# A change to a kernel

A Trainium2 kernel in Tile. Each change is traced through the code before it is run; then its result is given, and at the end why.

## The inputs

From the reference program:

~~~python
D_MODEL = 1024
BATCH = 1
SEQ = 512
DEPTH = 1
DEC_BATCH = 1
DEC_SEQ = 2048
PAST_LEN = 128
POOL_WINDOWS = (2, 4, 8, 16)
POOL_GROUPS = len(POOL_WINDOWS)
POOL_WIDTH = D_MODEL // 2
POOL_GROUP_DIM = POOL_WIDTH // POOL_GROUPS
N_HEADS = 8
QK_NOPE_DIM = 64
QK_ROPE_DIM = 32
QK_HEAD_DIM = QK_NOPE_DIM + QK_ROPE_DIM
V_HEAD_DIM = 64
Q_LORA_RANK = 256
KV_LORA_RANK = 128
ATTN_WIDTH = N_HEADS * V_HEAD_DIM
MIX_WIDTH = POOL_WIDTH + ATTN_WIDTH
IN_PROJ_WIDTH = POOL_WIDTH + Q_LORA_RANK + KV_LORA_RANK + QK_ROPE_DIM
Q_BLOCK = 128
ROPE_THETA = 10000.0
D_FF = 2816
CONV_WIDTH = 3
EPS = 1e-6
kernel_name = 'hymba_pool_mla_convffn_encoder'
_drawn_inputs = setup_inputs
def setup_inputs(seed: int = 0) -> dict:
    key = jax.random.key(seed)
    ks = jax.random.split(key, 20)
    f32 = jnp.float32
    def normal(k, shape, scale):
        return jax.random.normal(k, shape, f32) * scale
    def gain(k, shape):
        return 1.0 + 0.02 * jax.random.normal(k, shape, f32)
    return {
        'x_prompt': normal(ks[0], (BATCH, SEQ, D_MODEL), 1.0),
        'x_sample': normal(ks[1], (DEC_BATCH, DEC_SEQ, D_MODEL), 1.0),
        'norm_mix_g': gain(ks[2], (DEPTH, D_MODEL)),
        'w_in': normal(ks[3], (DEPTH, D_MODEL, IN_PROJ_WIDTH), D_MODEL ** -0.5),
        'q_norm_g': gain(ks[4], (DEPTH, Q_LORA_RANK)),
        'w_uq': normal(ks[5], (DEPTH, Q_LORA_RANK, N_HEADS * QK_HEAD_DIM), Q_LORA_RANK ** -0.5),
        'kv_norm_g': gain(ks[6], (DEPTH, KV_LORA_RANK)),
        'w_ukv': normal(ks[7], (DEPTH, KV_LORA_RANK, N_HEADS * (QK_NOPE_DIM + V_HEAD_DIM)), KV_LORA_RANK ** -0.5),
        'w_pool': normal(ks[8], (DEPTH, POOL_GROUPS, POOL_GROUP_DIM, POOL_GROUP_DIM), POOL_GROUP_DIM ** -0.5),
        'pool_scale': gain(ks[9], (DEPTH, POOL_WIDTH)),
        'w_out': normal(ks[10], (DEPTH, MIX_WIDTH, D_MODEL), MIX_WIDTH ** -0.5),
        'norm_ffn_g': gain(ks[11], (DEPTH, D_MODEL)),
        'w_up': normal(ks[12], (DEPTH, D_MODEL, 2 * D_FF), D_MODEL ** -0.5),
        'conv_w': normal(ks[13], (DEPTH, CONV_WIDTH, 2 * D_FF), CONV_WIDTH ** -0.5),
        'conv_b': normal(ks[14], (DEPTH, 2 * D_FF), 0.02),
        'w_down': normal(ks[15], (DEPTH, D_FF, D_MODEL), D_FF ** -0.5),
        'final_norm_g': gain(ks[16], (D_MODEL,)),
    }
def setup_inputs(seed=0):
    import zlib
    import numpy as np
    out = dict(_drawn_inputs(seed))
    spreads = {}
    factors = {'norm_mix_g': 4.712,
     'q_norm_g': 8.0,
     'kv_norm_g': 8.0,
     'pool_scale': 4.962,
     'norm_ffn_g': 13.149,
     'conv_b': 13.503,
     'final_norm_g': 8.164}
    for name, (base, spread) in spreads.items():
        noise = np.random.default_rng([zlib.crc32(name.encode()), seed]).standard_normal(out[name].shape)
        drawn = base * np.exp(spread * noise) if base else spread * noise
        out[name] = jnp.asarray(drawn.astype(out[name].dtype))
    for name, factor in factors.items():
        out[name] = (out[name] * factor).astype(out[name].dtype)
    return out
~~~

## The kernel

This version passes the check below. Parts that the changes do not touch are left out, as marked.

~~~python
import math
from contextlib import ExitStack
import numpy as np
import concourse.bass as bass
import concourse.tile as tile
from concourse import bass_isa, mybir
from concourse.masks import make_identity
from concourse._compat import with_exitstack
F16 = mybir.dt.float16
F32 = mybir.dt.float32
F32R = mybir.dt.float32r
I32 = mybir.dt.int32
AF = mybir.ActivationFunctionType
ALU = mybir.AluOpType
AX = mybir.AxisListType
PSUM = bass.MemoryType.PSUM
DRAM = bass.MemoryType.DRAM
P = 128
D = 1024
KT = D // P
POOL_W = 512
# ... lines 22 to 35 left out
LN_SHIFT = math.log(2.0 ** 14)
SCORE_SCALE = 1.0 / math.sqrt(QKD)
VW = 130
# ... lines 39 to 41 left out
def encoder(ctx, tc, ins, outs, seq_names=("x_prompt", "x_sample")):
# ... lines 43 to 46 left out
    for name, out in zip(seq_names, outs):
        s = ins[name].shape[1]
        seqs.append(dict(x=ins[name][0], y=out[0], S=s, base=base, name=name))
        base += s
    NTOK = base
    DFF = ins["w_down"].shape[1]
    NF = DFF // P
    cpool = ctx.enter_context(tc.tile_pool(name="const", bufs=1))
    dram = ctx.enter_context(tc.tile_pool(name="dram", bufs=1, space=DRAM))
    def tp(name, bufs, side="left", **kw):
        return tc.tile_pool(name=name, bufs=bufs, side=side, reuse_waits="tile", **kw)
    def small(shape, name, dt=F32, p=cpool, **kw):
        return p.tile(shape, dt, name=name, **kw)
    ident = small([P, P], "ident")
# ... lines 61 to 69 stand in the diff
        n_scale[0] += 1
        i = n_scale[0]
        if p is cpool:
            tags = [f"p2c{i}", f"p2s{i}", f"p2i{i}"]
        else:
            tags = ["p2c", f"p2s{n}", f"p2i{n}"]
        c = p.tile([P, n], F32, name=f"p2c{i}", tag=tags[0], bufs=bufs)
        s = p.tile([P, n], F32, name=f"p2s{i}", tag=tags[1], bufs=bufs)
        inv = p.tile([P, n], F32, name=f"p2i{i}", tag=tags[2], bufs=bufs)
        dve.tensor_scalar(out=c, in0=m, scalar1=1e-30, scalar2=1e30, op0=ALU.max, op1=ALU.min)
        dve.tensor_scalar(out=c.bitcast(I32), in0=c.bitcast(I32), scalar1=0x7F800000, scalar2=None,
                          op0=ALU.bitwise_and)
        dve.tensor_scalar(out=inv, in0=c, scalar1=pow2(1 - k), scalar2=None, op0=ALU.mult)
        dve.reciprocal(s, inv)
# ... lines 84 to 91 left out
    def recip(name, a, k=1.0, p=cpool):
        o = p.tile(list(a.shape), F32, name=name)
        if k != 1.0:
            dve.tensor_scalar(out=o, in0=a, scalar1=1.0 / k, scalar2=None, op0=ALU.mult)
            dve.reciprocal(o, o)
        else:
            dve.reciprocal(o, a)
        return o
    def split(hi, lo, src, scale=1.0):
        splits((hi, lo, src, scale))
    def splits(*parts):
        for hi, _, src, scale in parts:
            if isinstance(scale, float):
                act.activation(hi, src, AF.Copy, scale=scale)
            else:
                act.activation(hi, src, AF.Identity, scale=scale)
        for hi, lo, src, scale in parts:
            if isinstance(scale, float) and scale == 1.0:
                dve.tensor_tensor(out=lo, in0=src, in1=hi, op=ALU.subtract)
            else:
                dve.scalar_tensor_tensor(out=lo, in0=src, scalar=scale, in1=hi, op0=ALU.mult, op1=ALU.subtract)
    def scale_in_place(src, scale):
        dve.tensor_scalar(out=src, in0=src, scalar1=scale, scalar2=None, op0=ALU.mult)
    def split_by_pool(hi, lo, src, scale):
        if scale is not None:
            scale_in_place(src, scale)
        act.activation(hi, src, AF.Copy)
        pool.tensor_tensor(out=lo, in0=src, in1=hi, op=ALU.subtract)
    def rsqrt_steps(p, t, name):
        n = t.shape[-1]
        r = p.tile([P, n], F32, name=f"r_{name}", tag=f"rs_r{n}")
        pool.tensor_tensor(out=r, in0=t, in1=neg_half[:, :n], op=ALU.pow)
        yield r
# ... lines 125 to 128 left out
        yield r
# ... lines 130 to 154 left out
    def load_head(s, h):
        S = s["S"]
        i = 0 if s is seqs[0] else 1
# ... lines 158 to 167 left out
    gT = small([P, 23], "gT")
    ctab = small([P, 4, 2 * NF], "ctab")
    chunks = []
    for s in seqs:
        n = s["S"] // CT
        for c in range(n):
            chunks.append(dict(s=s, c=c, a0=c * CT, last=c == n - 1, id=f"{s['name'][2]}{c}"))
    NC = len(chunks)
    with tp("wA", 1) as wA, tp("pA", 2) as pA, tc.manual_schedule():
# ... lines 177 to 182 left out
        gs = small([P, 19], "gs")
        edge = wA.tile([P, 4, 2 * HALO], F32, name="edge")
        def load_x(k):
# ... lines 186 to 189 left out
            ch["xt"] = pA.tile([P, NT, D], F32, name=f"x_{ch['id']}", tag="xt")
# ... lines 191 to 198 left out
        def norm_sq(p, src, name, xn, steps=None):
            ssq = p.tile([P, NT], F32, name=f"ssq_{name}", tag="ssq")
            for t in range(NT):
                if steps:
                    next(steps)
                if xn is src:
# ... lines 205 to 207 left out
                act.activation(junk, src[:, t, :], AF.Square, accum_out=ssq[:, t:t + 1])
# ... lines 209 to 212 left out
        def norm_steps(p, src, name, xn, ssq, by_act=False):
            dve.tensor_scalar(out=ssq, in0=ssq, scalar1=1.0 / D, scalar2=EPS, op0=ALU.mult, op1=ALU.add)
            steps = rsqrt_steps(p, ssq, name)
            yield next(steps)
            r = next(steps)
            if by_act:
                dve.tensor_scalar(out=r, in0=r, scalar1=1024.0, scalar2=None, op0=ALU.mult)
                for t in range(NT):
                    act.activation(xn[:, t, :], src[:, t, :], AF.Identity, scale=r[:, t:t + 1])
# ... lines 222 to 227 left out
        def norm_T(ps, xn, hT, name, kp, g0):
            tpt = ps.tile([P, 2, CT], F32, name=f"tp_{name}{kp}", tag="mm" if ps is psM else "tp")
            for j in range(2):
                k = 2 * kp + j
                for t in range(NT):
                    pe.transpose(tpt[:, j, t * P:(t + 1) * P], xn[:, t, k * P:(k + 1) * P], ident)
# ... lines 234 to 240 left out
        raw = rawS_cm.enter_context(tp("rawS", 1, "right"))
# ... lines 242 to 245 left out
        w_uq_r = raw.tile([P, 2, H * QKD], F32, name="w_uq_r")
        w_ukv_r = raw.tile([P, H, 2, 64], F32, name="w_ukv_r")
        w_pl_r = raw.tile([P, 4, P], F32, name="w_pl_r")
        grow = raw.tile([23, P], F32, name="grow")
        crow = raw.tile([2 * NF, 4, P], F32, name="crow")
        am = raw.tile([P, 16], F32, name="am")
        amp = raw.tile([P, 8], F32, name="amp")
        amr = small([P, 16], "amr")
# ... lines 254 to 275 left out
        def amax(col, src, axis=AX.X, dst=None):
            d = am if dst is None else dst
            dve.tensor_reduce(d[:, col:col + 1], src, axis=axis, op=ALU.max, apply_absolute_value=True)
        def all_max(a, b):
            pool.partition_all_reduce(amr[:, a:b], am[:, a:b], channels=P, reduce_op=bass_isa.ReduceOp.max)
        gps = psL.tile([P, LATW], F32, name="gps", tag="lat")
        pe.transpose(gps[:, :23], grow, ident[:23, :23])
# ... lines 283 to 289 left out
        def w_lat_max(k):
            amax(k, w_lat_r[:, 2 * k:2 * k + 2, :], AX.XY, dst=amp)
# ... lines 292 to 316 left out
        def splits_lat():
            for kp in range(4):
# ... lines 319 to 321 left out
                if kp in (2, 3):
                    yield
# ... lines 324 to 329 left out
        amax(4, w_up_r[:, 0:2, :], AX.XY, dst=amp)
        for _ in rows:
            pass
        amax(5, w_up_r[:, 2:4, :], AX.XY, dst=amp)
        rawL_cm.close()
        def lat(k, ts, hook=None):
# ... lines 336 to 341 left out
            for t in ts:
# ... lines 343 to 346 left out
                ch["lps"].append(lp)
# ... lines 348 to 354 left out
            for t in ts:
                lp = ch["lps"][t]
                for j, (c0, c1) in enumerate(((0, QL), (QL, QL + KVL))):
                    junk = pA.tile([P, D], F32, name=f"junkl_{ch['id']}{t}{j}", tag="junk", bufs=1)
                    act.activation(junk[:, c0:c1], lp[:, c0:c1], AF.Square,
# ... lines 360 to 362 left out
        def lat_norm(k):
# ... lines 364 to 370 left out
            for t in range(NT):
                lp = ch["lps"][t]
                act.activation(latn[:, t, 0:QL], lp[:, 0:QL], AF.Identity, scale=r2[:, 2 * t:2 * t + 1])
                act.activation(latn[:, t, QL:QL + KVL], lp[:, QL:QL + KVL], AF.Identity,
                               scale=r2[:, 2 * t + 1:2 * t + 2])
# ... lines 376 to 384 left out
            pool.tensor_tensor(out=krr[:, :, 0:16], in0=krr[:, :, 0:16], in1=kt_[:, :, 0:16], op=ALU.subtract)
            pool.tensor_tensor(out=krr[:, :, 16:32], in0=krr[:, :, 16:32], in1=kt_[:, :, 16:32], op=ALU.add)
            ch["krr"] = krr
        def split_up(a, b):
            for k in range(a, b):
                hi, lo = (w_in_s[:, k, i, 0:POOL_W] for i in range(2))
                if k % 2:
                    split_by_pool(hi, lo, w_up_r[:, k, :], None)
                else:
                    split(hi, lo, w_up_r[:, k, :], swu[:, 0:1])
# ... lines 395 to 398 left out
        for k in range(2, 4):
            amax(4 + k, w_up_r[:, 2 * k:2 * k + 2, :], AX.XY, dst=amp)
# ... lines 401 to 408 left out
        for k in range(4):
            pe.transpose(cps[:, k, :], crow[:, k, :], ident[:2 * NF, :2 * NF])
# ... lines 411 to 415 left out
        uzc = small([P, NT, 2], "uzc")
        uzo = small([P, NT, 2], "uzo")
# ... lines 418 to 427 left out
        def upool(k, m):
# ... lines 429 to 442 left out
            if j == 1:
                act.activation(u[:, 2 * mp:2 * mp + 2, HALO:HALO + CT], ups, AF.Copy, scale=pow2(-21))
        def lat_T(k, part):
            ch = chunks[k]
            id_, latn, s, a0 = ch["id"], ch["latn"], ch["s"], ch["a0"]
            if part == 0:
                ch["lT"] = pA2.tile([P, 3, 2, CT], F16, name=f"lT_{id_}", tag="lT", bufs=2)
            lT = ch["lT"]
            t_ = psA.tile([P, 2, CT], F32, name=f"tl_{id_}{part}", tag="tp")
            if part == 0:
                for j in range(2):
                    for t in range(NT):
                        pe.transpose(t_[:, j, t * P:(t + 1) * P], latn[:, t, j * P:(j + 1) * P], ident)
# ... lines 456 to 458 left out
            for t in range(NT):
                pe.transpose(t_[:, 0, t * P:(t + 1) * P], latn[:, t, QL:QL + KVL], ident)
                pe.transpose(t_[:RD, 1, t * P:(t + 1) * P], ch["krr"][:, t, :], ident)
# ... lines 462 to 464 left out
        def keys_values(k, part):
            ch = chunks[k]
            id_, lT, s, a0 = ch["id"], ch["lT"], ch["s"], ch["a0"]
            if part == 0:
# ... lines 469 to 485 left out
        def queries(k):
# ... lines 487 to 503 left out
            dve.tensor_tensor(out=qa, in0=qps, in1=ch["rc"][:, 0:1, :].to_broadcast([P, 2, CT]), op=ALU.mult)
# ... lines 505 to 514 left out
        def pool_sums(k, u, eng):
            ch = chunks[k]
            c, last, id_ = ch["c"], ch["last"], ch["id"]
            W = CT + 2 * HALO
            bufs_ = [pA2.tile([P, 4, W], F32, name=f"s{id_}_{j}", tag=f"s{j}", bufs=1) for j in range(2)]
            cur, lo, hi = u, 0, W
            for lev in range(4):
                nxt = bufs_[lev % 2]
                if lev == 0:
                    lo += 1
                    x, y = cur[:, lev:, lo - 1:hi - 1], cur[:, lev:, lo:hi]
                else:
                    d = 2 ** (lev - 1)
                    lo, hi = lo + d, hi - d
                    x, y = cur[:, lev:, lo - d:hi - d], cur[:, lev:, lo + d:hi + d]
                eng.tensor_tensor(out=nxt[:, lev:, lo:hi], in0=x, in1=y, op=ALU.add)
                cur = nxt
                yield
            mid = slice(HALO, HALO + CT)
            es = []
            for cond, a, e in ((c == 0, 0, 0), (last, CT - HALO, HALO)):
                if cond:
                    for j in range(2):
# ... lines 538 to 540 left out
                        es.append((j, a, tmp))
            for g, w in enumerate(WINDOWS):
                sm = bufs_[g % 2][:, g, mid]
                dve.scalar_tensor_tensor(out=sm, in0=sm, scalar=1.0 / w, in1=u[:, g, mid],
                                         op0=ALU.mult, op1=ALU.subtract)
                yield
            for j, a, tmp in es:
                dve.tensor_tensor(out=bufs_[j][:, j::2, HALO + a:2 * HALO + a], in0=tmp,
                                  in1=u[:, j::2, HALO + a:2 * HALO + a], op=ALU.subtract)
            pls = pA2.tile([P, 2, 4, CT], F16, name=f"pls_{id_}", tag="pls", bufs=1)
            ch["pls"] = pls
            for j in range(2):
                split(pls[:, 0, j::2, :], pls[:, 1, j::2, :], bufs_[j][:, j::2, mid])
                yield
# ... lines 555 to 566 left out
        def halo(k):
# ... lines 568 to 571 left out
            else:
# ... lines 573 to 575 left out
                to_sum.append(k - 1)
            if ch["last"]:
                dve.memset(u[:, :, CT + HALO:CT + 2 * HALO], 0.0)
                to_sum.append(k)
        to_sum, to_mix = [], []
        cur_sum = [None]
        def sums(n=99):
            for _ in range(n):
                if cur_sum[0] is None:
# ... lines 585 to 589 left out
                if next(g, 1) == 1:
                    cur_sum[0] = None
                    to_mix.append(x)
# ... lines 593 to 599 left out
        amax(6, w_ukv_r[:, :, 0, :], AX.XY)
        amax(7, w_ukv_r[:, :, 1, :], AX.XY)
        amax(8, uq_v[:, :, :, 0:ND], AX.XYZ)
        amax(9, uq_v[:, :, :, ND:QKD], AX.XYZ)
        amax(10, w_pl_r, AX.XY)
# ... lines 605 to 611 left out
        qm = small([P, 1], "qm")
# ... lines 613 to 623 left out
        def split_uq(k):
            src = uq_v[:, k]
            hi, lo = (w_uq_s[:, k, i, :] for i in range(2))
            split(v(hi, 0, 512, ND), v(lo, 0, 512, ND), src[:, :, 0:ND], swq[:, 0:1])
            splits(*((v(hi, c, c + P, HR), v(lo, c, c + P, HR), src[:, :, r:r + HR], swqb[:, 0:1])
# ... lines 629 to 665 left out
        cs = recip("cs", qk_f, SCORE_SCALE)
        iswp = recip("iswp", swp)
        rho = small([P, 4], "rho")
# ... lines 669 to 717 left out
        lat_T(k, 1)
        keys_values(k - 1, 1)
        sums(4)
        sums()
        keys_values(k, 0)
        keys_values(k, 1)
        queries(k)
        mix()
        psA_cm.close()
    wC = out_ctx.enter_context(tp("wC", 1))
    w_o = wC.tile([P, 9, D], F32, name="w_o")
    iswo = wC.tile([P, 1], F32, name="iswo")
# ... lines 730 to 736 stand in the diff
            nc.sync.dma_start(w_o[:, m + 1, :], wo[:, m, :])
            yield
        for m in range(8):
            f = rho[:, m:m + 1] if m < 4 else ikv[:, 0:1]
            dve.tensor_copy(f2[:, m:m + 1], f)
            yield
            for hf in range(2):
                dve.tensor_reduce(am2[:, 2 * m + hf:2 * m + hf + 1], w_o[:, m + 1, hf * 512:hf * 512 + 512], axis=AX.X,
                                  op=ALU.max, apply_absolute_value=True)
                yield
            am_ = am2[:, 2 * m:2 * m + 2]
# ... lines 748 to 756 stand in the diff
        yield
        for m in range(2):
            yield from split_w_out(m, 4)
    def split_w_out(m, n=2):
        w = D // n
        for j in range(n):
            c = slice(j * w, j * w + w)
            split(w_o_part(m, 0)[:, c], w_o_part(m, 1)[:, c], w_o[:, m + 1, c], f2[:, m:m + 1])
            yield
    pCa = out_ctx.enter_context(tp("pCa", 2))
    psS_cm = ExitStack()
    psS = psS_cm.enter_context(tp("psS", 6, space=PSUM))
# ... lines 769 to 777 left out
    def c_oT(k, mp, n=2, ps=None):
# ... lines 779 to 785 left out
        if ps is None:
            ps = psY.tile([P, 2, CT], F32, name=f"tpo_{id_}{mp}", tag="tp")
        m0 = mp * n
        for j in range(n):
            for t in range(NT):
                pe.transpose(ps[:, j, t * P:(t + 1) * P], ch["ot"][:, t, (m0 + j) * P:(m0 + j + 1) * P], ident)
        split(mat[:, 0, m0:m0 + n, :], mat[:, 1, m0:m0 + n, :], ps)
    def c_mm(ch, t, nn, m, ps):
        for i, (a, b) in enumerate(THREE):
            pe.matmul(ps, ch["mpt" if m < 4 else "mat"][:, a, m % 4, t * P:(t + 1) * P],
                      w_o_part(m, b)[:, nn * 512:(nn + 1) * 512],
                      start=m == 0 and i == 0, stop=m == 7 and i == 2)
    with tp("pB", 2) as pB, tp("psX", 1, "right", space=PSUM) as psX, \
         tp("psT", 1, "right", space=PSUM) as psT, tc.manual_schedule():
        kq[1] = pB
        ones_f = pB.tile([P, 256], F32, name="ones_f", tag="mr2")
        dve.memset(ones_f, 1.0)
        ones2 = pB.tile([P, P], F32R, name="ones2", bufs=1)
# ... lines 804 to 809 stand in the diff
            nkt = S // P
            nq = min(2, nkt) if nkt <= 4 else 1
            w = nq * P
            assert nkt * w <= 2048
            n = 512 // w
            banks = [(t, min(t + n, nkt)) for t in range(0, nkt, n)]
            ne = min(3, len(banks))
            for h in range(H):
                for q0 in range(0, S, w):
                    units.append(dict(s=s, h=h, q0=q0, nq=nq, w=w, nkt=nkt, banks=banks, early=range(ne),
                                      late=range(ne, len(banks)), first=q0 == 0, st={}))
        heads = [(s, h) for s in seqs for h in range(H)]
        state = {}
        nbank = [0]
        def bank(name):
            nbank[0] += 1
            return (psS if nbank[0] % 7 else psT).tile([P, 512], F32, name=name, tag="st")
        def st_scores(i, b):
            u = units[i]
            s, h, w = u["s"], u["h"], u["w"]
            if u["first"] and b == 0:
                j = [x for x in range(len(heads)) if heads[x][0] is s and heads[x][1] == h][0]
# ... lines 832 to 834 left out
            st = u["st"][b] = bank(f"st_{i}_{b}")
            t0, t1 = u["banks"][b]
            for t in range(t0, t1):
                for n, (x, y) in enumerate(THREE):
                    pe.matmul(st[:, (t - t0) * w:(t - t0 + 1) * w], kt[:, x, t * P:(t + 1) * P],
                              qt[:, y, u["q0"]:u["q0"] + w], start=n == 0 and t == t0, stop=n == 2,
                              skip_group_check=True)
        def st_max(i, b):
            u = units[i]
            w = u["w"]
            t0, t1 = u["banks"][b]
            st = u["st"][b]
            if t1 - t0 == 4:
                if b == 0:
                    u["mx3"] = pB.tile([P, P, 3], F32, name=f"mx3_{i}", tag="mx3")
                if b == 3:
                    u["mx2"] = pB.tile([P, P], F32, name=f"mx2_{i}", tag="mx2")
                dve.tensor_reduce(u["mx2"] if b == 3 else u["mx3"][:, :, b], st.rearrange("p (t q) -> p q t", q=w),
                                  axis=AX.X, op=ALU.max)
            elif b:
                for t in range(2):
                    dve.tensor_tensor(out=u["mx"][:, :w], in0=st[:, t * w:(t + 1) * w], in1=u["mx"][:, :w], op=ALU.max)
            else:
                u["mx"] = pB.tile([P, 256], F32, name=f"mx_{i}", tag="mx")
                dve.tensor_reduce(u["mx"][:, :w], st[:, :(t1 - t0) * w].rearrange("p (t q) -> p q t", q=w), axis=AX.X,
                                  op=ALU.max)
        def st_fold(i):
            u = units[i]
# ... lines 863 to 883 stand in the diff
            nq = u["nq"]
            mc = pB.tile([P, 2], F32, name=f"mc_{i}", tag="mc")
            m = mc[:, 0:nq]
            dve.tensor_reduce(m, u["xp"].rearrange("p (j k) -> p j k", j=nq), axis=AX.X, op=ALU.max)
            hi, lo = p3[:, 0:nq, :, 0], p3[:, 0:nq, :, 1]
            mb = m.rearrange("p (j o) -> p j o", o=1).to_broadcast([P, nq, 4])
# ... lines 890 to 905 stand in the diff
            w = u["w"]
            t0, t1 = u["banks"][b]
            n = t1 - t0
            r = slice(32 * b, 32 * b + 2)
            pe.matmul(u["st"][b][:, :n * w].rearrange("p (t q) -> p t q", q=w), ones2[r, :],
                      u["mr"][r, :w].rearrange("p (o q) -> p o q", o=1).to_broadcast([2, n, w]), start=False,
                      stop=True, skip_group_check=True, tile_position=(32 * b, 0))
        def cols(u, b):
            t0, t1 = u["banks"][b]
            return slice(t0 * u["w"], t1 * u["w"])
        def st_exp(i, b):
            u = units[i]
# ... lines 918 to 934 stand in the diff
        def st_lo(i, b):
            u = units[i]
            c = cols(u, b)
            pool.tensor_tensor(out=u["pl"][:, c], in0=u["pf"][:, c], in1=u["ph"][:, c], op=ALU.subtract)
        def st_pv(i, part):
# ... lines 940 to 946 stand in the diff
            jobs = [(j, t) for j in range(nq) for t in range(nkt)]
            n = len(jobs)
            parts = PARTS
            for j, t in jobs[parts[part] * n // 16:parts[part + 1] * n // 16]:
                c0 = t * w + j * P
                pe.matmul(op[:, j, 0:129], u["ph"][:, c0:c0 + P], V[:, k0 + t, h, 0:129], start=t == 0, stop=False)
                pe.matmul(op[:, j, 64:129], u["pl"][:, c0:c0 + P], V[:, k0 + t, h, 64:129], start=False,
                          stop=t == nkt - 1)
        def st_out(i):
            u = units[i]
            s, h, nq, op = u["s"], u["h"], u["nq"], u["op"]
            qi = u["q0"] // P
            grp = qi // 4
            key = ("t", s["base"], h, grp)
            if key not in state:
                state[key] = pB.tile([P, 4, VW], F32, name=f"t_{i}", tag="tacc")
            tt = state[key]
            act.activation(tt[:, qi % 4:qi % 4 + nq, 0:129], op[:, 0:nq, 0:129], AF.Copy)
            if (qi + nq) % 4 == 0 or (qi + nq) * P == s["S"]:
                n = qi % 4 + nq
                pool.tensor_tensor(out=tt[:, :n, 64:128], in0=tt[:, :n, 64:128], in1=tt[:, :n, 0:64], op=ALU.add)
        def st_out2(i):
            u = units[i]
            s, h, nq = u["s"], u["h"], u["nq"]
            qi = u["q0"] // P
            grp = qi // 4
            tt = state["t", s["base"], h, grp]
            if (qi + nq) % 4 == 0 or (qi + nq) * P == s["S"]:
                n = qi % 4 + nq
                ri = pB.tile([P, 4], F32, name=f"ri_{i}", tag="ri")
                dve.reciprocal(ri[:, :n], tt[:, :n, 128])
                okey = ("o", s["base"], h // 2, grp)
                if h % 2 == 0:
                    state[okey] = pB.tile([P, 4, P], F32, name=f"o_{i}", tag="opair", bufs=5)
                ot = state[okey]
                b0 = (h % 2) * 64
                dve.tensor_tensor(out=ot[:, :n, b0:b0 + 64], in0=tt[:, :n, 64:128],
                                   in1=ri[:, :n].rearrange("p (n o) -> p n o", o=1).to_broadcast([P, n, 64]), op=ALU.mult)
                if h % 2 == 1:
                    r0 = grp * 512
# ... lines 987 to 995 stand in the diff
                if (t, nn) not in ps_first:
                    ps_first[t, nn] = psS.tile([P, 512], F32, name=f"ps_C0{t}{nn}", tag="st")
                c_mm(chunks[0], t, nn, m, ps_first[t, nn])
        def run(fn, k, *a):
            if 0 <= k < NU:
                fn(k, *a)
        def some(fn, k, bs):
            if 0 <= k < NU:
                for b in bs:
                    if b < len(units[k]["banks"]):
                        fn(k, b)
# ... lines 1007 to 1029 stand in the diff
            l3=lambda i: some(st_lo, i, [3]),
# ... lines 1031 to 1043 stand in the diff
            for x in order.split():
                step[x](i)
            if i >= NU // 4 and i % 4 in (0, 1):
                next(prep, None)
            if i == NU - 8:
                for _ in prep:
                    pass
# ... lines 1051 to 1072 stand in the diff
    ups, downs = [x[0] for x in blocks], [x[1] for x in blocks]
    CMAX = 512
    BMAX = max(sum(n for _, _, n in b) for b in downs)
    NCH = max(len(b) for b in ups + downs)
    NTM = CMAX // P
    PIECES = [(p0, min(8, NF - p0)) for p0 in range(0, NF, 8)]
    w_up = ins["w_up"][0].rearrange("(k p) f -> p k f", p=P)
    w_dn = ins["w_down"][0].rearrange("(f p) d -> p f d", p=P)
    ffn_ctx = ExitStack()
    pW = ffn_ctx.enter_context(tp("pW", 3, "right"))
    pE = ffn_ctx.enter_context(tp("pE", 2, "right"))
    pH = ffn_ctx.enter_context(tp("pH", NCH, "right"))
# ... lines 1085 to 1096 left out
    def load_h2(bi, ci):
# ... lines 1098 to 1107 left out
        h2.append((t.rearrange("p (k r) t -> p k r t", r=2)[:, :, :, a - a0:hi - a0], hi - a, a == 0, last))
# ... lines 1109 to 1113 left out
    def load_up(bi, f):
        raws = []
        for side in range(2):
            col = f + side * NF
            wr = pW.tile([P, KT, P], F32, name=f"wr_{bi}_{f}_{side}", tag="wr")
            nc.sync.dma_start(wr, w_up[:, :, col * P:(col + 1) * P])
            raws.append(wr)
# ... lines 1121 to 1123 left out
    def prep_up(bi, f, raws, ws):
        if bi == 0:
            am = pE.tile([P, 2], F32, name=f"wam_{f}", tag="wam")
            for side, wr in enumerate(raws):
                dve.tensor_reduce(am[:, side:side + 1], wr, axis=AX.XY, op=ALU.max, apply_absolute_value=True)
            ar = pE.tile([P, 2], F32, name=f"war_{f}", tag="war")
            pool.partition_all_reduce(ar, am, channels=P, reduce_op=bass_isa.ReduceOp.max)
            yield
            sc, inv = pow2_scale(ar, 15, p=pE)
            dve.tensor_copy(sF2[:, :, f], sc)
            for side in range(2):
                c = cw2[:, :, side, f:f + 1]
                dve.tensor_scalar(out=c, in0=c, scalar1=inv[:, side:side + 1], scalar2=None, op0=ALU.mult)
        for side, wr in enumerate(raws):
            col = f + side * NF
            w = pW.tile([P, KT, 2, P], F16, name=f"ws_{bi}_{f}_{side}", tag="ws", bufs=4)
            split(w[:, :, 0, :], w[:, :, 1, :], wr, sF[:, col:col + 1])
            ws.append(w)
            yield
    def up_chunk(bi, f, ci, ws, h2, gm, hook=None):
# ... lines 1144 to 1146 left out
        for side in range(2):
            col = f + side * NF
            ps = psU_[0].tile([P, 512], F32, name=f"up_{bi}_{f}_{ci}_{side}", tag="u")
            m = 0
            for k in range(KT):
                if hook and (side, k) == (0, 2):
                    hook()
                for x, y in THREE:
                    pe.matmul(ps[:, :ncol], ws[side][:, k, x, :], ht[:, k, y, :ncol],
                              start=m == 0, stop=m == 3 * KT - 1)
                    m += 1
            c = pE.tile([P, CMAX], F32, name=f"c_{bi}_{f}_{ci}_{side}", tag=f"c{side}",
                        bufs=2 if side == 0 else NCH + 1)
            act.activation(c[:, :n], ps[:, :n], AF.Identity, scale=cw[:, 1, col:col + 1], bias=ctab[:, 3, col:col + 1])
# ... lines 1161 to 1171 left out
            cc.append(c)
# ... lines 1173 to 1175 left out
        dve.tensor_reduce(gm[:, ci:ci + 1], gf[:, :n], axis=AX.X, op=ALU.max, apply_absolute_value=True)
        return gf
    def up_scale(bi, f, gm):
        gmx = pE.tile([P, 1], F32, name=f"gmx_{bi}_{f}", tag="gmx")
        dve.tensor_reduce(gmx, gm[:, :len(ups[bi])], axis=AX.X, op=ALU.max)
# ... lines 1181 to 1191 left out
    def g_scale(bi, nm, f0, f1, rr):
        imx = pE.tile([P, 1], F32, name=f"imx{nm}_{bi}", tag="imx")
        dve.tensor_reduce(imx, invG[:, f0:f1], axis=AX.X, op=ALU.max)
        imr = pE.tile([P, 1], F32, name=f"imr{nm}_{bi}", tag=f"imr{nm}")
        pool.partition_all_reduce(imr, imx, channels=P, reduce_op=bass_isa.ReduceOp.max)
        sM = pE.tile([P, 1], F32, name=f"sM{nm}_{bi}", tag="sM")
        dve.reciprocal(sM, imr)
        dve.tensor_scalar(out=rr[:, f0:f1], in0=invG[:, f0:f1], scalar1=sM[:, 0:1], scalar2=None, op0=ALU.mult)
        return imr
    def load_down(bi, d):
        raws = []
        for pi, (p0, pn) in enumerate(PIECES):
            wr = pW.tile([P, 8, P], F32, name=f"wd_{bi}_{d}_{pi}", tag="wr")
            nc.sync.dma_start(wr[:, :pn, :], w_dn[:, p0:p0 + pn, d * P:(d + 1) * P])
            raws.append(wr)
        return raws
    def max_down(d, raws):
        am = pE.tile([P, 4], F32, name=f"dam_{d}", tag="dam")
        for pi, (p0, pn) in enumerate(PIECES):
            dve.tensor_reduce(am[:, pi:pi + 1], raws[pi][:, :pn, :], axis=AX.XY, op=ALU.max, apply_absolute_value=True)
        am1 = pE.tile([P, 1], F32, name=f"dam1_{d}", tag="dam1")
        dve.tensor_reduce(am1, am[:, :len(PIECES)], axis=AX.X, op=ALU.max)
        ar = pE.tile([P, 1], F32, name=f"dar_{d}", tag="dar")
        pool.partition_all_reduce(ar, am1, channels=P, reduce_op=bass_isa.ReduceOp.max)
# ... lines 1216 to 1220 left out
    def split_down(bi, d, raws, rr, f0, f1, out):
        if f0 >= f1:
            return
        fs = pE.tile([P, NF], F32, name=f"fs_{bi}_{d}_{f0}", tag="fs")
        dve.tensor_scalar(out=fs[:, f0:f1], in0=rr[:, f0:f1], scalar1=sD[:, d:d + 1], scalar2=None, op0=ALU.mult)
        for f in range(f0, f1):
            pi, fi = divmod(f, 8)
            if fi == 0:
                out.append(pW.tile([P, 8, 2, P], F16, name=f"wds_{bi}_{d}_{pi}", tag="ws", bufs=4))
            w = out[pi]
            split(w[:, fi, 0, :], w[:, fi, 1, :], raws[pi][:, fi, :], fs[:, f:f + 1])
    def down_mm(bi, d, ci, w, f0, f1, acc, hooks=()):
        s, a, n = downs[bi][ci]
        o = sum(x[2] for x in downs[bi][:ci])
        for f in range(f0, f1):
            part = int(f == NF - 1)
            if f in (0, NF - 1):
                acc[part] = psU_[0].tile([P, 512], F32, name=f"dn{part}_{bi}_{d}_{ci}", tag="u")
            if f in hooks:
                run_post()
            for x, y in THREE:
                pe.matmul(acc[part][:, :n], w[f // 8][:, f % 8, x, :], G_[0][:, f, y, o:o + n],
                          start=f in (0, NF - 1) and (x, y) == (0, 0), stop=f >= NF - 2 and (x, y) == (1, 0))
    def down_sum(bi, d, ci, acc, ysc):
        n = downs[bi][ci][2]
        yt = pE.tile([P, CMAX], F32, name=f"yt_{bi}_{d}_{ci}", tag="c0")
        act.activation(yt[:, :n], acc[0][:, :n], AF.Identity, scale=ysc[0][:, 0:1])
# ... lines 1248 to 1250 left out
    def down_post(bi, d, ci, yt, ys, ssq):
        nt = downs[bi][ci][2] // P
        yp = psY.tile([P, 4, P], F32, name=f"yp_{bi}_{d}_{ci}", tag="tp")
        for t in range(nt):
            pe.transpose(yp[:, t, :], yt[:, t * P:(t + 1) * P], ident)
        dst = ys[ci][:, :nt, d * P:(d + 1) * P]
        dve.tensor_tensor(out=dst, in0=yp[:, :nt, :], in1=dst, op=ALU.add)
        for t in range(nt):
            act.activation(yp[:, t, :], ys[ci][:, t, d * P:(d + 1) * P], AF.Square, accum_out=ssq[ci][:, t, d:d + 1])
# ... lines 1260 to 1263 left out
    def gained(y, d, eng):
        g = fng[:, d * P:(d + 1) * P].rearrange("p (o c) -> p o c", o=1).to_broadcast([P, y.shape[1], P])
        eng.tensor_tensor(out=y, in0=y, in1=g, op=ALU.mult)
# ... lines 1267 to 1273 left out
    def final_norm(bi, ci, ys, ssq):
# ... lines 1275 to 1278 left out
        dve.tensor_reduce(sq[:, :nt], ssq[ci][:, :nt, :], axis=AX.X, op=ALU.add)
# ... lines 1280 to 1282 left out
        parts = 2 if end else 1
        w = D // parts
        for t in range(nt):
            for j in range(parts):
                c = slice(j * w, j * w + w)
                y = ys[ci][:, t, c]
                if t % 2:
                    act.activation(y, y, AF.Identity, scale=r[:, t:t + 1])
# ... lines 1291 to 1294 left out
    with tp("pC", 2) as pC, tc.manual_schedule():
        dve.tensor_scalar(out=i2, in0=sg2, scalar1=1024.0, scalar2=None, op0=ALU.mult)
        dve.reciprocal(i2, i2)
# ... lines 1298 to 1307 left out
        def c_add(ch, t, ps):
            xt = ch["xt"]
            for nn in range(2):
                c = slice(nn * 512, (nn + 1) * 512)
                dve.scalar_tensor_tensor(out=xt[:, t, c], in0=ps[t, nn], scalar=iswo[:, 0:1], in1=xt[:, t, c],
                                         op0=ALU.mult, op1=ALU.add)
        def c_norm(k):
# ... lines 1315 to 1324 left out
            for t in range(NT):
# ... lines 1326 to 1328 left out
                act.activation(rows[:, t, :, 0, :], x, AF.Copy)
                pool.tensor_tensor(out=rows[:, t, :, 1, :], in0=x, in1=rows[:, t, :, 0, :], op=ALU.subtract)
                nc.sync.dma_start(s["h2"][a0 + t * P:a0 + (t + 1) * P, :], rows[:, t].rearrange("p k r c -> p (k r c)"))
        gB = pC.tile([P, D], F32, name="gB", bufs=1)
        nc.scalar.dma_start(gB, ins["norm_ffn_g"].to_broadcast([P, D]))
        c_load(0)
        c_load(1)
        for k in range(NC):
# ... lines 1337 to 1347 left out
            else:
                pss = {(t, nn): psS.tile([P, 512], F32, name=f"ps_C{k}{t}{nn}", tag="st")
# ... lines 1350 to 1352 left out
                for t in range(NT):
                    for nn in range(2):
                        for m in range(8):
                            if m % 4 == 0:
# ... lines 1357 to 1359 left out
                                if k == NC - 2 and sl == 2:
                                    prep = prep_up(0, 0, raws, nxt)
                                if k == NC - 2 and sl % 2 == 0:
                                    next(prep, None)
# ... lines 1364 to 1379 left out
    with tp("pG", 1) as pG, tc.manual_schedule():
        G_[0] = pG.tile([P, NF, 2, BMAX], F16, name="G")
        fng = pG.tile([P, D], F32, name="fng")
        nc.scalar.dma_start(fng, ins["final_norm_g"].rearrange("(o d) -> o d", o=1).to_broadcast([P, D]))
# ... lines 1384 to 1386 left out
        for bi, (up, dn) in enumerate(blocks):
            nb = len(up)
            rr = pE.tile([P, NF], F32, name=f"rr_{bi}", tag="rr")
            for f in range(NF):
# ... lines 1391 to 1399 left out
                prep = iter(()) if last else prep_up(bi, f + 1, raws, nxt)
                if gfs:
                    next(prep, None)
                for ci in range(len(gfs), nb):
                    gfs.append(up_chunk(bi, f, ci, ws, h2, gm, run_post))
                    if bi and f == 0 and ci == 0:
                        raws = load_up(bi, 1)
                        prep = prep_up(bi, 1, raws, nxt)
                        continue
                    if not last:
                        run_all(prep)
                        continue
                    if ci == 0:
                        imA = g_scale(bi, "A", 0, NF - 1, rr)
# ... lines 1414 to 1421 left out
                run_all(prep)
# ... lines 1423 to 1426 left out
            imB = g_scale(bi, "B", NF - 1, NF, rr)
# ... lines 1428 to 1433 left out
            for ci, (s, a, n) in enumerate(dn):
                t = pH.tile([P, NTM, D], F32, name=f"y_{bi}_{ci}", tag="hy")
                nc.sync.dma_start(t[:, :n // P, :], s["x1"][a:a + n, :].rearrange("(t p) d -> p t d", p=P))
                ys.append(t)
                ssq.append(pE.tile([P, NTM, KT], F32, name=f"ssq_{bi}_{ci}", tag=f"fssq{ci}", bufs=1))
            h2.clear()
            for d in range(KT):
                w, dws = dws, []
                ysc = []
                for nm, im in (("A", imA), ("B", imB)):
                    y_ = pE.tile([P, 1], F32, name=f"ysc{nm}_{bi}_{d}", tag=f"ysc{nm}")
                    dve.tensor_tensor(out=y_, in0=isD[:, d:d + 1], in1=im, op=ALU.mult)
                    ysc.append(y_)
# ... lines 1447 to 1449 left out
                elif bi + 1 < len(blocks):
                    raws = load_up(bi + 1, 0)
                    nxt = []
                    prep = prep_up(bi + 1, 0, raws, nxt)
                accs = [{} for _ in dn]
                for ci in range(nb):
                    if d == 0 and ci == 0 and nb > 1:
                        cuts = sorted({0, min(16, NF - 1), NF - 1, NF})
                        for f0, f1 in zip(cuts, cuts[1:]):
                            for cj in range(2):
                                if (f1, cj) != (NF, 1):
                                    down_mm(bi, d, cj, w, f0, f1, accs[cj])
# ... lines 1462 to 1471 left out
                    if not more and bi + 1 < len(blocks) and ci == min(1, nb - 1):
                        next(prep, None)
# ... lines 1474 to 1479 left out
                    if mids:
                        post.append((bi, d, ci, down_sum(bi, d, ci, accs[ci], ysc), ys, ssq))
                    if more and bi == 0 and ci == 0 and d > 0:
                        ar = max_down(d + 1, raws)
                    if not mids:
                        if more:
                            split_down(bi, d + 1, raws, rr, 8, min(16, NF), dws)
                        elif bi + 1 < len(blocks):
                            run_all(prep)
                        post.append((bi, d, ci, down_sum(bi, d, ci, accs[ci], ysc), ys, ssq))
# ... lines 1490 to 1493 left out
def ffn_blocks(seqs):
# ... lines 1495 to 1497 left out
    for runs in ([(b, 0, h), (a, 0, a["S"])], [(b, h, b["S"] - h)]):
        up, down = [], []
        for s, t, n in runs:
            end = t + n
            x = t
            while x < end:
                m = end - x if end - x <= 511 or (end == s["S"] and end - x == 512) else 511
                up.append((s, x, m))
                x += m
            down += [(s, x, min(512, end - x)) for x in range(t, end, 512)]
        blocks.append((up, down))
    return blocks
def shape_constants(S):
# ... lines 1511 to 1514 left out
    row = np.concatenate([cos, sin], axis=1).reshape(S // P, P, RD).transpose(1, 0, 2)
    col = np.stack([np.tile(cos.T, (H, 1)), np.tile(sin.T, (H, 1))], axis=1) * np.float32(2.0 ** -20)
# ... lines 1517 to 1541 left out
~~~

## The check

Each version is built for the chip and then run in the instruction-level simulator with its race detector on. The run must end, and the outputs must be finite and agree with the reference within bounds. A version can fail by a data race, a semaphore race, a deadlock, NaN or inf, wrong values, a read of memory that it has not written, or a refusal by the build. The simulator fills memory that was never written with NaN and refuses most reads of bytes that still belong to an earlier tile. Tile gives a tile its slot at its first write; tiles of one tag take their slots in the order in which the code first writes them, while other ready work may be reordered; a deadlock over slots is found when the kernel is built.

## Change 1, to the kernel above

~~~diff
--- before.py
+++ after.py
@@ -61,9 +61,7 @@
     make_identity(nc, ident)
     neg_half = small([P, 16], "neg_half")
     dve.memset(neg_half, -0.5)
-    ln_shift = small([P, 1], "ln_shift")
-    dve.memset(ln_shift, LN_SHIFT)
-    act.activation(small([P, 1], "warm"), ln_shift, AF.Square)
+    act.activation(small([P, 1], "warm"), neg_half[:, 0:1], AF.Square)
     n_scale = [0]
     def pow2_scale(m, k, p=cpool, bufs=None):
         n = m.shape[-1]
@@ -730,7 +728,7 @@
     f2 = wC.tile([P, 8], F32, name="f2")
     def w_o_part(m, part):
         return w_o[:, m, part * 512:part * 512 + 512].bitcast(F16)
-    def prep_w_out(raw):
+    def prep_w_out(raw, bank):
         am2 = raw.tile([P, 17], F32, name="am2", bufs=1)
         wo = ins["w_out"][0].rearrange("(k p) n -> p k n", p=P)
         for m in range(8):
@@ -748,9 +746,16 @@
             dve.tensor_scalar(out=am_, in0=am_, scalar1=f2[:, m:m + 1], scalar2=None, op0=ALU.mult)
         dve.tensor_reduce(am2[:, 16:17], am2[:, 0:16], axis=AX.X, op=ALU.max, apply_absolute_value=True)
         yield
+        pm = bank("pm")
+        pe.transpose(pm[0:1, 0:P], am2[:, 16:17], ident)
+        yield
+        m1 = raw.tile([1, 1], F32, name="m1", bufs=1)
+        dve.tensor_reduce(m1, pm[0:1, 0:P], axis=AX.X, op=ALU.max)
+        yield
+        pe.transpose(pm[:, 0:1], m1.to_broadcast([1, P]), ident[:1, :1])
+        yield
         amr2 = raw.tile([P, 1], F32, name="amr2", bufs=1)
-        pool.partition_all_reduce(amr2, am2[:, 16:17], channels=P, reduce_op=bass_isa.ReduceOp.max)
-        yield
+        dve.tensor_copy(amr2, pm[:, 0:1])
         swo, swo_i = pow2_scale(amr2, 15)
         dve.tensor_copy(iswo, swo_i)
         dve.tensor_scalar(out=f2, in0=f2, scalar1=swo[:, 0:1], scalar2=None, op0=ALU.mult)
@@ -804,6 +809,9 @@
         dve.tensor_copy(ones2, ones_f[:, 0:P])
         p3 = pB.tile([P, 2, 4, 32], F32, name="p3", bufs=1)
         dve.memset(p3, 0.0)
+        shift = pB.tile([P, 1], F32, name="shift", bufs=1)
+        dve.reciprocal(shift, cs)
+        dve.tensor_scalar(out=shift, in0=shift, scalar1=LN_SHIFT, scalar2=None, op0=ALU.mult)
         units = []
         for s in seqs:
             S = s["S"]
@@ -863,21 +871,15 @@
             if len(u["banks"]) == 4:
                 u["mx"] = pB.tile([P, 256], F32, name=f"mx_{i}", tag="mx")
                 dve.tensor_reduce(u["mx"][:, 0:P], u["mx3"], axis=AX.X, op=ALU.max)
-        def side_tile(i):
-            if ("x", i) not in state:
-                state["x", i] = psX.tile([P, 512], F32, name=f"x_{i}", tag="x")
-            return state["x", i]
         def st_T(i):
             u = units[i]
+            x = state["x", i] = psX.tile([P, 512], F32, name=f"x_{i}", tag="x")
             parts = [u["mx"][:, j * P:(j + 1) * P] for j in range(u["nq"])]
             if u["nq"] == 1:
-                if i > LAG and units[i - 1 - LAG]["nq"] > 1:
-                    dve.tensor_tensor(out=parts[0], in0=parts[0], in1=u["mx2"], op=ALU.max)
-                else:
-                    parts.append(u["mx2"])
-            xp = u["xp"] = side_tile(i - 1)[:, 512 - len(parts) * P:]
+                parts.append(u["mx2"])
+            u["xp"], u["mrp"] = x[:, 0:256], x[:, 512 - u["w"]:]
             for j, part in enumerate(parts):
-                pe.matmul(xp[:, j * P:(j + 1) * P], part, ident, is_transpose=True, start=True, stop=True,
+                pe.matmul(u["xp"][:, j * P:(j + 1) * P], part, ident, is_transpose=True, start=j == 0, stop=True,
                           skip_group_check=True)
         def st_redT(i):
             u = units[i]
@@ -890,16 +892,16 @@
             dve.tensor_scalar(out=hi.bitcast(I32), in0=mb.bitcast(I32), scalar1=-4096, scalar2=None,
                               op0=ALU.bitwise_and)
             for j in range(nq):
-                dve.tensor_scalar(out=lo[:, j], in0=mb[:, j], scalar1=p3[:, j, 0, 0:1], scalar2=None,
-                                  op0=ALU.subtract)
+                dve.tensor_scalar(out=lo[:, j], in0=mb[:, j], scalar1=p3[:, j, 0, 0:1], scalar2=shift[:, 0:1],
+                                  op0=ALU.subtract, op1=ALU.subtract)
         def st_rep(i):
             u = units[i]
             nq, w = u["nq"], u["w"]
             for j in range(nq):
-                pe.matmul(u["xp"][:, j * P:(j + 1) * P], p3[:, j].rearrange("p a b -> p (a b)"), ident,
-                          is_transpose=True, start=True, stop=True, skip_group_check=True)
+                pe.matmul(u["mrp"][:, j * P:(j + 1) * P], p3[:, j].rearrange("p a b -> p (a b)"), ident,
+                          is_transpose=True, start=False, stop=True, skip_group_check=True)
             mr = pB.tile([P, 256], F32R, name=f"mr2_{i}", tag="mr2")
-            act.activation(mr[:, :w], u["xp"][:, :w], AF.Copy, scale=-1.0)
+            act.activation(mr[:, :w], u["mrp"][:, :w], AF.Copy, scale=-1.0)
             u["mr"] = mr
         def st_r1(i, b):
             u = units[i]
@@ -918,17 +920,16 @@
             if b == 0:
                 u["pf"] = pB.tile([P, 2048], F32, name=f"pf_{i}", tag="pf")
             c = cols(u, b)
-            act.activation(u["pf"][:, c], u["st"][b][:, :c.stop - c.start], AF.Exp, bias=ln_shift[:, 0:1],
-                           scale=cs[:, 0:1])
-        def st_hi(i, b):
+            act.activation(u["pf"][:, c], u["st"][b][:, :c.stop - c.start], AF.Exp, scale=cs[:, 0:1])
+        def st_hi(i, b, n=1, eng=None):
             u = units[i]
             if "ph" not in u:
                 u["ph"] = pB.tile([P, 2048], F16, name=f"ph_{i}", tag="ph", bufs=3)
                 u["pl"] = pB.tile([P, 2048], F16, name=f"pl_{i}", tag="pl", bufs=3)
-            c = cols(u, b)
-            if len(u["banks"]) == 4:
-                c = slice(c.start, cols(u, b + 1).stop)
-            if b:
+            if b >= len(u["banks"]):
+                return
+            c = slice(cols(u, b).start, cols(u, b + n - 1).stop)
+            if eng is dve:
                 dve.tensor_copy(u["ph"][:, c], u["pf"][:, c])
             else:
                 act.activation(u["ph"][:, c], u["pf"][:, c], AF.Copy)
@@ -940,7 +941,7 @@
             u = units[i]
             s, h, nq, nkt, w = u["s"], u["h"], u["nq"], u["nkt"], u["w"]
             if part == 0:
-                op = side_tile(i + LAG) if units[min(i + LAG + 1, NU - 1)]["nq"] == 1 else bank(f"op_{i}")
+                op = state["x", i + 2] if i + 2 < NU else bank(f"op_{i}")
                 u["op"] = op[:, :2 * 129].rearrange("p (j c) -> p j c", j=2)
             op = u["op"]
             k0 = s["base"] // P
@@ -987,9 +988,8 @@
                     nc.sync.dma_start(s["ma"][r0:r0 + n * P, (h // 2) * P:(h // 2 + 1) * P]
                                       .rearrange("(t p) c -> p t c", p=P), ot[:, :n, :])
         NU = len(units)
-        prep = prep_w_out(pB)
-        LAG = 2
-        PARTS = [0, 10, 16]
+        prep = prep_w_out(pB, bank)
+        PARTS = [0, 8, 16]
         ps_first = {}
         def c_mm2(t, m):
             for nn in range(2):
@@ -1007,23 +1007,26 @@
         step = dict(
             r=lambda i: some(st_r1, i, range(4)),
             e=lambda i: some(st_exp, i, range(4)),
-            A=lambda i: run(st_pv, i - LAG, 0),
-            P=lambda i: run(st_pv, i - LAG, 1),
+            e0=lambda i: some(st_exp, i, range(3)),
+            e1=lambda i: some(st_exp, i, [3]),
+            A=lambda i: run(st_pv, i - 1, 0),
+            B=lambda i: run(st_pv, i - 2, 1),
             L=lambda i: some(st_scores, i + 1, [3]),
             a=lambda i: some(st_scores, i + 2, [0]),
             b=lambda i: some(st_scores, i + 2, [1]),
             c=lambda i: some(st_scores, i + 2, [2]),
             t=lambda i: some(st_scores, i + 3, [0]),
             u=lambda i: some(st_scores, i + 3, [1]),
-            v=lambda i: some(st_max, i + 3, [0]),
-            w=lambda i: some(st_max, i + 3, [1]),
             M=lambda i: some(st_max, i + 1, [3]),
             x=lambda i: some(st_max, i + 2, [0]),
             y=lambda i: some(st_max, i + 2, [1]),
             z=lambda i: some(st_max, i + 2, [2]),
             F=lambda i: run(st_fold, i + 2),
-            h=lambda i: run(st_hi, i, 0),
-            f=lambda i: run(st_hi, i, len(units[i]["banks"]) // 2) if i >= 0 else None,
+            h0=lambda i: run(st_hi, i, 0),
+            h1=lambda i: run(st_hi, i, 1),
+            f1=lambda i: run(st_hi, i, 1, 1, dve),
+            f2=lambda i: run(st_hi, i, 2, 1, dve),
+            f3=lambda i: run(st_hi, i, 3, 1, dve),
             l0=lambda i: some(st_lo, i, [0]),
             l1=lambda i: some(st_lo, i, [1]),
             l2=lambda i: some(st_lo, i, [2]),
@@ -1031,13 +1034,13 @@
             T=lambda i: run(st_T, i + 1),
             d=lambda i: run(st_redT, i + 1),
             R=lambda i: run(st_rep, i + 1),
-            o=lambda i: run(st_out, i - LAG),
-            q=lambda i: run(st_out2, i - LAG - 1))
-        START = ["a b x y", "a b T d t x u y R", "r e T d t R x y u f l1 h l0",
-                 "r e T d t R x y u f l1 h l0", "r e T d A P R x y f l1 h l0 o q"]
-        ORDER2 = "r e A P o T d a b x R f l1 y h q l0 c z F"
-        TURN = "r e A L a P M x T d o b h f R y l0 l1 c z F q"
-        ORDER = "r e A L a P M x T d o b h R y l0 l1 c z F f l2 l3 q"
+            o=lambda i: run(st_out, i - 2),
+            q=lambda i: run(st_out2, i - 3))
+        START = ["a b x y", "a b T d t x u y R", "r e T d t R x y u f1 l1 h0 l0",
+                 "r e T d t R x y u f1 l1 h0 l0 A", "r e B o T d R x y f1 l1 h0 l0 A"]
+        ORDER2 = "r e B o T d a b x R f1 l1 y h0 A q l0 c z F"
+        TURN = "r e B o L a M x T d b h0 f1 R y l0 l1 A c z F q"
+        ORDER = "r e0 B L o e1 a M f2 T d b c h0 R h1 l2 l0 l1 A x y z F f3 l3 q"
         for i in range(-2, NU):
             now, then = (units[min(max(k, 0), NU - 1)]["nq"] for k in (i, i + 1))
             order = START[i + 2] if i + 2 < len(START) else ORDER if now == 1 else TURN if then == 1 else ORDER2
@@ -1051,22 +1054,21 @@
                 c_load_m(0)
                 c_load_m(1)
         todo = [(0, 0), (0, 1), (1, 0), (1, 1), (0, 2), (1, 2), (0, 3), (1, 3)]
-        for i in range(NU, NU + LAG):
-            for part in range(2):
-                run(st_pv, i - LAG, part)
-            run(st_out2, i - LAG - 1)
-            run(st_out, i - LAG)
-            m = i - NU
+        st_pv(NU - 2, 1)
+        st_pv(NU - 1, 0)
+        st_out(NU - 2)
+        st_pv(NU - 1, 1)
+        st_out(NU - 1)
+        for m in range(2):
             if m == 1:
                 for mp in range(2):
                     c_oT(0, mp, 2, psS.tile([P, 512], F32, name=f"tpo_C0{mp}", tag="st")
                          .rearrange("p (m t) -> p m t", m=2))
-            if m == LAG - 1:
                 st_out2(NU - 1)
             for x in range(3 * m + 2, 3 * m + 5):
                 list(split_w_out(x))
-            for t, m in todo[:4]:
-                c_mm2(t, m)
+            for t, k in todo[:4]:
+                c_mm2(t, k)
             del todo[:4]
     mix_ctx.close()
     blocks = ffn_blocks(seqs)
~~~

### Trace

1. Hunks in order.
- `ln_shift` goes; the warm-up activation reads `neg_half[:, 0:1]`.
- `prep_w_out` takes `bank`. The Pool all-reduce becomes two PE transposes through a PSUM tile `pm`, with a DVE maximum `m1` between them.
- New `shift` [P,1] in pB.
- `side_tile` goes. `st_T` allocates `x_{i}` (psX, one slot), with `xp` at columns 0:256 and `mrp` at 512-w:512.
- `st_redT` subtracts `shift`. `st_rep` writes `mrp` with start=False.
- `st_exp` loses its bias, and `st_hi` is reworked per bank and engine.
- `st_pv` puts `op` in `state["x", i + 2]`, or in a bank for the last two units.
- `LAG` goes, and PARTS, the step table, the order strings and the tail change.

2. Warm-up: `memset(neg_half, -0.5)` precedes the read, and all its bytes are written. Closed by that line. Whether an unprinted line still names `ln_shift` or `side_tile` cannot be seen.

3. Does the shift give the same exponent? `shift = LN_SHIFT/cs`. `lo = (m - hi) - shift`, and the copy with scale -1.0 makes hi and lo sum to `-m + shift`. Exp then gets cs*(s-m)+LN_SHIFT. Rounding of lo to F32R is larger than before, but each bank of a query receives the same pair, so the error scales numerator and denominator alike. The peak stays near 2^14, inside fp16. Two pointer scalars share fp32, as the Trainium skill's VectorE page asks. `shift` is written before any unit runs. The shape of `qk_f` is left out; every printed use is `cs[:, 0:1]`.

4. Accumulation bits in `x_i`. `st_T` j=0 has start=True: it clears the bank's bits and sets columns 0:128. j=1 with start=False finds clear bits at 128:256 and overwrites. `st_rep` writes 256:384 and 384:512 for w=256, or 384:512 for w=128, also clear, so it overwrites. The skill's PSUM page gives exactly this rule and says an fp32 transpose sets bits. For nq=1, `xp` holds `mx` and `mx2`, and redT with j=1 reduces all 256 columns. Both are right.

5. Does `op` trample anything? It covers columns 0:258, and `mrp` begins at 256 for w=256. At step i the tile is x_{i+1}: T, d, R of unit i+1, then A of unit i-1. In ORDER2, TURN, ORDER and the START entries with A, A follows R, whose ACT read is of the same tile and is tracked. B and `o` come in step i+1, before T allocates x_{i+2}. With nq=2, jobs 0:4 are j=0 and 4:8 are j=1; the j=1 start clears bits only after j=0 has finished. One psX slot suffices.

6. Are ph, pl and pf complete? Prompt units have 2 banks: f1 and h0, l1 and l0. Sample units have 4: f2, h0, h1, f3 and l2, l0, l1, l3. Every low part follows its high part. ph has three slots; ph_{i-3} was last read by B in step i-1, before ph_i. pf_{i-2} was last read in step i-2. Nothing is missing.

7. Unit counts: prompt S=512 gives nkt=4, w=256, 2 units per head, 16 in all. Sample S=2048 gives w=128, 4 banks, 128 units. NU=144.

8. Score banks: `bank` rotates six psS slots and one psT slot, seven in all. ORDER at i=16: before it, unit 16 holds four banks and unit 17 three. e0 frees 16's banks 0-2, L takes 17's bank 3, e1 frees the last, and a, b, c take unit 18's banks 0-2. TURN at i=15 frees unit 15 first and also ends with seven. The loop fits, with exactly zero slots spare at the end of each ORDER step up to i=141.

9. Where does `pm = bank("pm")` fall? `next(prep)` runs after the order string, for i >= 36 with i%4 in (0,1). Yields before `pm`: 8 loads, then 8*(1+2)=24, then 1 after the final reduction, giving 33. The 34th call reaches `pm`. Calls come two per four units, so the 34th is i = 36+4*16+1 = 101, before the drain at NU-8=136.

10. State at the end of step 101: unit 102 holds banks 0-3 and unit 103 holds banks 0-2. That is seven live tiles, and seven consecutive bank numbers contain exactly one psT use, so both pools are full. `pm` needs the slot of unit 102's bank 0. Its last reader is `st_exp(102, 0)` in step 102, and that reads what `st_r1(102, 0)` accumulates on PE. `pe.transpose(pm...)` stands before that `st_r1` in PE's code order. In that order the transpose waits for the exp, the exp waits for `st_r1`, and `st_r1` stands behind the transpose: a cycle.

11. Could reordering rescue it? The block is under `tc.manual_schedule()`, and the order strings are hand-tuned so that e0 precedes L; both point to code order. Were `st_r1` and the exps hoisted, `pm` could get its slot. But it then stays live until the copy in the 37th call: i=104 reduction, i=105 second transpose, i=108 copy. Six slots remain for a loop that needs seven, so the later steps would have to be hoisted too. Under code order, a second jam lies in step 102.

12. Other places. The two transposes of `pm` have legal shapes: [P,1] to [1,P], and [1,P] against `ident[:1, :1]` to [P,1], with DVE reading PSUM. `amr2` is fully written. In the tail, op_142 and op_143 use banks when scores are exhausted. Units 141 and 142 need no `st_out2`, since qi=13 and 14 end no group. Splits 2-7 and all eight `todo` pairs are still covered.

13. Weighing: the new PSUM packing, the folded shift and the orders hold. The fault met first is the eighth bank tile, `pm`, asked for at i=101 with all seven slots held by scores whose release lies behind it on PE. The forecast is a slot deadlock found when the kernel is built; the doubt is whether the manual schedule permits hoisting.

Verdict before the run: it deadlocks (chance of passing: 13 in 100).

### Result

The version deadlocked.

~~~text
DeadlockException: Deadlock detected!
Tile pm_16065 (needed by I-16066, InstMatmult from kernel.py::750) is waiting for a slot of tag 'st' of pool 'psS' (bufs=6); all of that tag's slots are held by st_102_0_15857, st_102_2_15895, st_102_3_15966, st_103_0_15982, st_103_1_16007, st_103_2_16020.
If the tiles on a line above must be live at the same time, raise bufs= for their tag or give some of them another tag.
  line 1541, in kernel: nc = build(arrays)
  line 1534, in build: with tile.TileContext(nc) as tc:
~~~

## Trying a fix

Steps 9 and 10 of the trace found this fault. `pm` is the first `pe.transpose` of `prep_w_out`; the six `st` holders are scores of units 102 and 103, and the seventh, `st_102_1`, sits in psT. A repair must place `pm` outside the score rotation, in psX between `o` and `T`, where that slot is idle.

~~~diff
--- before.py
+++ after.py
@@ -729,5 +729,5 @@
     def w_o_part(m, part):
         return w_o[:, m, part * 512:part * 512 + 512].bitcast(F16)
-    def prep_w_out(raw, bank):
+    def prep_w_out(raw, side):
         am2 = raw.tile([P, 17], F32, name="am2", bufs=1)
         wo = ins["w_out"][0].rearrange("(k p) n -> p k n", p=P)
@@ -747,12 +747,9 @@
         dve.tensor_reduce(am2[:, 16:17], am2[:, 0:16], axis=AX.X, op=ALU.max, apply_absolute_value=True)
         yield
-        pm = bank("pm")
+        pm = side.tile([P, 512], F32, name="pm", tag="x")
         pe.transpose(pm[0:1, 0:P], am2[:, 16:17], ident)
-        yield
         m1 = raw.tile([1, 1], F32, name="m1", bufs=1)
         dve.tensor_reduce(m1, pm[0:1, 0:P], axis=AX.X, op=ALU.max)
-        yield
         pe.transpose(pm[:, 0:1], m1.to_broadcast([1, P]), ident[:1, :1])
-        yield
         amr2 = raw.tile([P, 1], F32, name="amr2", bufs=1)
         dve.tensor_copy(amr2, pm[:, 0:1])
@@ -989,5 +986,5 @@
                                       .rearrange("(t p) c -> p t c", p=P), ot[:, :n, :])
         NU = len(units)
-        prep = prep_w_out(pB, bank)
+        prep = prep_w_out(pB, psX)
         PARTS = [0, 8, 16]
         ps_first = {}
@@ -1046,7 +1043,7 @@
             order = START[i + 2] if i + 2 < len(START) else ORDER if now == 1 else TURN if then == 1 else ORDER2
             for x in order.split():
+                if x == "T" and i >= NU // 4 and i % 4 in (0, 1):
+                    next(prep, None)
                 step[x](i)
-            if i >= NU // 4 and i % 4 in (0, 1):
-                next(prep, None)
             if i == NU - 8:
                 for _ in prep:
~~~

In step 101, B and `o` finish with x_101 before `pm` takes the psX slot, and one `next(prep)` now runs through the copy before `T` writes x_102. The score rotation keeps exactly seven tiles. From i=36 every order is ORDER, with one `T` after `o`, and 51 calls still reach the 34th. The remaining risk is a fault hidden until now: the broadcast transpose of `m1`, the shift's rounding, or the end of the loop. Chance of passing: 80 in 100.

The patched version passed the check.

The pass shows that `pm` no longer asks for an `st` slot and that no second fault stopped the check; nothing was run on a chip. The patch cures the fault and keeps the transposes. The psX placement is not the only possible repair, as "must" above suggests: the all-reduce that the change removed took no `st` slot either. The patch adds a wait: in step 101 `T` writes `x_102` only after `pm` has been copied out. It also moves every call of `prep` in the loop ahead of `T`, though only that one needs it. No run tested that move alone.

## Why change 1 failed

The deciding slot rule, that a tile takes its slot at its first write and must wait for a release when all of its tag's slots are held, comes from the check's text and the message; the deadlock also rests on the code order that `tc.manual_schedule()` keeps on PE. Before the change `pool.partition_all_reduce` wrote its result to SBUF, so `prep_w_out` took no PSUM slot and the seven score slots were exactly enough.

On a chip. The build stops while the instructions are being ordered, so no program exists and nothing reaches a chip.

The trace in hindsight. Step 10 decided it, resting on the counts in steps 7 to 9, which hold when recounted. One remark in step 3 is false: it says that every printed use of `cs` is `cs[:, 0:1]`, but the new line `dve.reciprocal(shift, cs)` takes `cs` whole.

Step 11's further jam holds by arithmetic: with `pm` live, `c` in step 102 would ask for an eighth slot. This was not run. That step inferred code order from `tc.manual_schedule()`; the result settles that no hoisting rescued the build.

Step 2 (`ln_shift`, `side_tile`) and step 3 (the shape of `qk_f`) leaned on left-out lines. The patched version leaves those lines untouched, so its pass removes the doubts for the simulator.

To carry over. When a change takes one more tile from a pool that a hand-ordered software pipeline already fills, work out at which iteration the request falls, count the live tiles there, and check whether the instruction that frees the next slot, or anything that it waits for, stands behind the request in the order of the requesting engine. Here the exp that frees the slot runs on another engine, but it waits for `st_r1`, which stands behind the transpose on PE.
